# Two transformer layers: retention, differential attention, convolution, stick-breaking attention, FFNs

A Trainium2 kernel in Tile, and a series of changes to it. Each change is traced through the code, then its result is given.

The kernel keeps 256 tokens by 1024 channels transposed, as eight residual tiles `h[k]` of [128, 256], and runs every block in place on them. `Weights` streams each weight block by DMA into `rawp`, and ScalarE and VectorE split it into a high and a low part in `hip` and `lop`, so that each weight product is three matmuls accumulated in PSUM by `mm3`. Background generators in `bg` are stepped by `bg.tick()` inside `lin1`, `lin2` and `linv`, which places the attention heads, statistics and convolution between the projections. `Norm` prepares scaled inputs chunk by chunk and computes the token scale `R2`, which is applied after the matmul. Tile derives the semaphores from the tiles that each instruction reads and writes, and a tag's slots pass from tile to tile after their last accesses.

## The inputs

The reference program's inputs, by name, type and shape:

~~~text
x: float32 [1, 256, 1024]
norm_g: float32 [1, 1024]
w_in: float32 [1, 1024, 9216]
ret_norm_g: float32 [1, 1024]
ret_w_o: float32 [1, 1024, 1024]
diff_q_norm_g: float32 [1, 64]
diff_k_norm_g: float32 [1, 64]
diff_lq1: float32 [1, 64]
diff_lk1: float32 [1, 64]
diff_lq2: float32 [1, 64]
diff_lk2: float32 [1, 64]
diff_sub_norm_g: float32 [1, 1024]
diff_w_o: float32 [1, 1024, 1024]
w_out: float32 [1, 1024, 1024]
ffn1_norm_2: float32 [2, 1024]
ffn1_w_gate_2: float32 [2, 1024, 2816]
ffn1_w_up_2: float32 [2, 1024, 2816]
ffn1_w_down_2: float32 [2, 2816, 1024]
mix_norm_2: float32 [2, 1024]
ffn2_norm_2: float32 [2, 1024]
ffn2_w_gate_2: float32 [2, 1024, 2816]
ffn2_w_up_2: float32 [2, 1024, 2816]
ffn2_w_down_2: float32 [2, 2816, 1024]
conv_w_pw1_2: float32 [1, 1024, 2048]
conv_b_pw1_2: float32 [1, 2048]
conv_w_dw_2: float32 [1, 31, 1024]
conv_b_dw_2: float32 [1, 1024]
conv_ln_g_2: float32 [1, 1024]
conv_ln_b_2: float32 [1, 1024]
conv_w_pw2_2: float32 [1, 1024, 1024]
conv_b_pw2_2: float32 [1, 1024]
kv_norm_2: float32 [1024]
w_kv_2: float32 [1024, 2048]
attn_w_q_2: float32 [1, 1024, 1024]
attn_w_o_2: float32 [1, 1024, 1024]
final_norm_2: float32 [1024]
~~~

## The kernel

This version passes the check below.

~~~python
from contextlib import ExitStack
import numpy as np
import concourse.bass as bass
import concourse.tile as tile
from concourse import mybir
F32 = mybir.dt.float32
F32R = mybir.dt.float32r
AF = mybir.ActivationFunctionType
ALU = mybir.AluOpType
AX = mybir.AxisListType
P = 128
S = 256
D = 1024
KD = D // P
DFF = 2816
KF = DFF // P
FSPLIT = (0, 8, 15, 22)
TAPS = 31
PAD = TAPS - 1
EPS = 1e-6
LN_EPS = 1e-5
NEG = -1.0e30
LAM_INIT = 0.2
SLOT = KD * P
_PCOLS = [
    ("norm_g", 8), ("ret_g", 8), ("sub_g", 8), ("q_g", 1), ("k_g", 1), ("lq1", 1), ("lk1", 1),
    ("lq2", 1), ("lk2", 1), ("f1n", 16), ("mixn", 16), ("f2n", 16), ("kvn", 8), ("finn", 8),
    ("b_pw1", 16), ("b_dw", 8), ("ln_g", 8), ("ln_b", 8), ("b_pw2", 8), ("w_dw", 8 * TAPS),
]
PCOL = {}
NPC = 0
for _n, _w in _PCOLS:
    PCOL[_n] = NPC
    NPC += _w
_CCOLS = [("ident", 128), ("dist", 384), ("tri", 128), ("smask", 384), ("decay", 8 * 256)]
CCOL = {}
NCC = 0
for _n, _w in _CCOLS:
    CCOL[_n] = (NCC, _w)
    NCC += _w
class Weights:
    def __init__(self, nc, raw, hi, lo, order, ahead_dma, ahead_split):
        self.nc, self.raw, self.hi, self.lo = nc, raw, hi, lo
        self.order = order
        self.ad, self.asp = ahead_dma, ahead_split
        self.raws, self.pairs = [], []
        self.pos = 0
    def _dma(self, i):
        ap = self.order[i]
        n = ap.shape[1] * ap.shape[2]
        t = self.raw.tile([P, SLOT], F32, tag="wraw", name=f"wraw{i}")
        self.nc.sync.dma_start(out=t[:, :n], in_=ap.rearrange("p a b -> p (a b)"))
        self.raws.append(t)
    def _split(self, i):
        ap = self.order[i]
        n = ap.shape[1] * ap.shape[2]
        r = self.raws[i]
        h = self.hi.tile([P, SLOT], F32R, tag="whi", name=f"whi{i}")
        l = self.lo.tile([P, SLOT], F32R, tag="wlo", name=f"wlo{i}")
        self.nc.scalar.activation(h[:, :n], r[:, :n], AF.Copy)
        self.nc.vector.tensor_tensor(l[:, :n], r[:, :n], h.bitcast(F32)[:, :n], op=ALU.subtract)
        self.raws[i] = None
        sh = dict(a=ap.shape[1])
        self.pairs.append((
            h[:, :n].rearrange("p (a b) -> p a b", **sh), l[:, :n].rearrange("p (a b) -> p a b", **sh)
        ))
    def fill(self):
        last = len(self.order)
        while len(self.pairs) < min(self.pos + self.asp, last):
            while len(self.raws) < min(len(self.pairs) + self.ad, last):
                self._dma(len(self.raws))
            self._split(len(self.pairs))
        while len(self.raws) < min(len(self.pairs) + self.ad, last):
            self._dma(len(self.raws))
    def next(self):
        self.fill()
        w = self.pairs[self.pos]
        self.pairs[self.pos] = None
        self.pos += 1
        return w
class Rows:
    def __init__(self, gens=()):
        self.q = list(gens)
    def add(self, g):
        self.q.append(g)
    def tick(self):
        for g in list(self.q):
            try:
                next(g)
            except StopIteration:
                self.q.remove(g)
    def drain(self):
        while self.q:
            self.tick()
def block_kernel(tc, A, out, taps=None):
    nc = tc.nc
    taps = taps or {}
    es = ExitStack()
    with es:
        body(es, tc, nc, A, out, taps)
def body(es, tc, nc, A, out, taps):
    PSUM = bass.MemoryType.PSUM
    const = es.enter_context(tc.tile_pool(name="const", bufs=1))
    rawp = es.enter_context(tc.tile_pool(name="rawp", bufs=5))
    hip = es.enter_context(tc.tile_pool(name="hip", bufs=5))
    lop = es.enter_context(tc.tile_pool(name="lop", bufs=5))
    xp = es.enter_context(tc.tile_pool(name="xp", bufs=1))
    small = es.enter_context(tc.tile_pool(name="small", bufs=2))
    plin = es.enter_context(tc.tile_pool(name="plin", bufs=3, space=PSUM))
    psc = es.enter_context(tc.tile_pool(name="psc", bufs=2, space=PSUM))
    pat = es.enter_context(tc.tile_pool(name="pat", bufs=2, space=PSUM))
    psm = es.enter_context(tc.tile_pool(name="psm", bufs=1, space=PSUM))
    es.enter_context(tc.manual_schedule())
    def tap(name, t, shape):
        if name in taps:
            nc.sync.dma_start(out=taps[name], in_=t)
    w_in = A["w_in"]
    order = []
    for seg, n in (("qd", 8), ("kd", 8)):
        o = {"qd": 24, "kd": 32}[seg]
        order += [w_in[o + i] for i in range(n)]
    order += [A["w_vd"][i] for i in range(8)]
    order += [w_in[i] for i in range(0, 8)]
    order += [A["w_vr"][i] for i in range(8)]
    order += [w_in[48 + i] for i in range(8)]
    order += [w_in[16 + i] for i in range(8)]
    order += [w_in[56 + i] for i in range(8)]
    order += [w_in[64 + i] for i in range(8)]
    order += [A["w_do"][i] for i in range(8)]
    order += [A["w_ro"][i] for i in range(8)]
    order += [A["w_out"][i] for i in range(8)]
    def ffn_order(nm, l):
        o = []
        for f in range(KF):
            o += [A[nm + "g"][l, f], A[nm + "u"][l, f]]
        for n in range(KD):
            o += [A[nm + "d"][l, n][:, a:b, :] for a, b in zip(FSPLIT, FSPLIT[1:])]
        return o
    order += ffn_order("f1", 0)
    for c in range(KD):
        order += [A["w_p1"][c], A["w_p1"][8 + c]]
    order += [A["w_p2"][c] for c in range(KD)]
    order += ffn_order("f2", 0)
    order += [A["w_k"][c] for c in range(KD)]
    order += ffn_order("f1", 1)
    order += [A["w_q"][c] for c in range(4)]
    order += [A["w_v"][c] for c in range(4)]
    order += [A["w_q"][c] for c in range(4, 8)]
    order += [A["w_v"][c] for c in range(4, 8)]
    order += [A["w_ao"][c] for c in range(KD)]
    order += ffn_order("f2", 1)
    W = Weights(nc, rawp, hip, lop, order, 5, 4)
    h = [xp.tile([P, S], F32, name=f"h{k}") for k in range(KD)]
    prm = const.tile([P, NPC], F32, name="prm")
    W._dma(0)
    nc.scalar.dma_start(out=prm, in_=A["params"])
    for k in range(KD):
        (nc.scalar if k % 2 else nc.gpsimd).dma_start(out=h[k], in_=A["x"][:, k, :])
    cst = const.tile([P, 1024], F32, name="cst")
    nc.gpsimd.dma_start(out=cst, in_=A["consts"][:, 0:1024])
    def pc(name, j=0):
        c = PCOL[name] + j
        return prm[:, c:c + 1]
    def cc(name):
        o, n = CCOL[name]
        return cst[:, o:o + n]
    ident = cc("ident")
    ones = const.tile([P, P], F32, name="ones")
    nc.vector.memset(ones, 1.0)
    epst = const.tile([P, 2], F32, name="epst")
    nc.vector.memset(epst[:, 0:1], EPS)
    nc.vector.memset(epst[:, 1:2], LN_EPS)
    half = const.tile([P, 2], F32, name="half")
    nc.vector.memset(half, 0.0)
    nc.vector.memset(half[0:64, 0:1], 1.0)
    nc.vector.memset(half[64:128, 1:2], 1.0)
    ident_r = const.tile([P, P], F32R, name="ident_r")
    nc.scalar.activation(ident_r, ident, AF.Copy)
    def mm(o, l, r, start, stop, **kw):
        nc.tensor.matmul(o, l, r, start=start, stop=stop, **kw)
    def mm3(o, wh, wl, xh, xl, start, stop, **kw):
        mm(o, wh, xh, start, False, **kw)
        mm(o, wh, xl, False, False, **kw)
        mm(o, wl, xh, False, stop, **kw)
    def split(dst_hi, dst_lo, src):
        nc.scalar.activation(dst_hi, src, AF.Copy)
        nc.vector.tensor_tensor(dst_lo, src, dst_hi.bitcast(F32), op=ALU.subtract)
    xpool = {"x": xp}
    def newx(tag):
        xp = xpool[tag]
        return (
            [xp.tile([P, S], F32R, tag=f"{tag}h{k}", name=f"{tag}h{k}") for k in range(KD)],
            [xp.tile([P, S], F32R, tag=f"{tag}l{k}", name=f"{tag}l{k}") for k in range(KD)],
        )
    class Norm:
        def __init__(self, targets, stats=True):
            self.targets = targets
            self.x = [newx(t) for t, _, _ in targets]
            self.stats = stats
            self.acc = None
        def chunk(self, k):
            for (tag, gn, gj), (xh, xl) in zip(self.targets, self.x):
                g = pc(gn, gj + k)
                nc.scalar.activation(xh[k], h[k], AF.Copy, scale=g)
                nc.vector.scalar_tensor_tensor(
                    out=xl[k], in0=h[k], scalar=g, in1=xh[k].bitcast(F32),
                    op0=ALU.mult, op1=ALU.subtract)
            if not self.stats:
                return
            if k == 0:
                self.acc = small.tile([P, S], F32, tag="nacc", name="nacc")
                nc.gpsimd.tensor_tensor(self.acc, h[k], h[k], op=ALU.mult)
            elif k < KD - 1:
                sq = small.tile([P, S], F32, tag="nsq", name="nsq")
                nc.gpsimd.tensor_tensor(sq, h[k], h[k], op=ALU.mult)
                nc.gpsimd.tensor_tensor(self.acc, self.acc, sq, op=ALU.add)
            else:
                self.sq = small.tile([P, S], F32, tag="nsq7", name="nsq7")
                nc.scalar.activation(self.sq, h[k], AF.Square)
        def finish(self):
            ss = psm.tile([P, 512], F32, tag="sm", name="ss")
            for t in range(2):
                for j, src in enumerate((self.acc, self.sq)):
                    mm(ss[:, t:t + 1], src[:, t * P:(t + 1) * P], ones[:, 0:1], j == 0, j == 1)
            r = small.tile([P, 2], F32, tag="rtok", name="rtok")
            nc.scalar.activation(r, ss[:, 0:2], AF.Sqrt, scale=1.0 / D, bias=epst[:, 0:1])
            self.rtok = small.tile([P, 2], F32, tag="rtok2", name="rtok2")
            nc.vector.reciprocal(self.rtok, r)
            rb = psm.tile([P, 512], F32, tag="sm", name="rb")
            for t in range(2):
                mm(rb[:, t * P:(t + 1) * P], self.rtok[:, t:t + 1].to_broadcast([P, P]), ident, True, True)
            self.R = small.tile([P, S], F32, tag="R", name="R")
            nc.scalar.activation(self.R, rb[:, 0:S], AF.Copy)
            self.R2 = self.R[:, None, :].to_broadcast([P, 2, S])
    bg = Rows()
    def lin1(ps, xh, xl, kn=KD):
        wh, wl = W.next()
        for k in range(kn):
            mm3(ps, wh[:, k, :], wl[:, k, :], xh[k], xl[k], k == 0, k == kn - 1)
        bg.tick()
    def lin2(ps, xh, xl, late=False, mid=None):
        if late:
            ws = [W.next(), W.next()]
            for c in range(2):
                wh, wl = ws[c]
                for k in range(KD - 1):
                    mm3(ps[:, c * S:(c + 1) * S], wh[:, k, :], wl[:, k, :], xh[k], xl[k],
                        c == 0 and k == 0, False)
            if mid is not None:
                mid()
            k = KD - 1
            for c in range(2):
                wh, wl = ws[c]
                mm3(ps[:, c * S:(c + 1) * S], wh[:, k, :], wl[:, k, :], xh[k], xl[k], False, c == 1)
            bg.tick()
            bg.tick()
        else:
            for c in range(2):
                wh, wl = W.next()
                for k in range(KD):
                    mm3(ps[:, c * S:(c + 1) * S], wh[:, k, :], wl[:, k, :], xh[k], xl[k],
                        c == 0 and k == 0, c == 1 and k == KD - 1)
                bg.tick()
    def lint():
        return plin.tile([P, 512], F32, tag="lin", name="lin")
    def two(ps):
        return ps.rearrange("p (a b) -> p a b", a=2)
    def linv(xh, xl, half_i, dst, rtok, tiles):
        ps = [lint(), lint()]
        for kq in range(tiles):
            wh, wl = W.next()
            for j in range(2):
                k = kq * 2 + j
                for t in range(2):
                    ts = slice(t * P, (t + 1) * P)
                    mm3(ps[t], xh[k][:, ts], xl[k][:, ts], wh[:, j, :], wl[:, j, :],
                        k == 0, k == KD - 1)
            bg.tick()
        for t in range(2):
            nc.scalar.activation(dst[:, t, half_i * 512:(half_i + 1) * 512], ps[t], AF.Copy,
                                 scale=rtok[:, t:t + 1])
    def rsqrt_rows(ss_ps, G, scale, pool):
        r = pool.tile([P, 2 * G], F32, tag="rr", name="rr")
        nc.scalar.activation(r, ss_ps[:, 0:2 * G], AF.Sqrt, scale=scale, bias=epst[:, 0:1])
        r2 = pool.tile([P, 2 * G], F32, tag="rr2", name="rr2")
        nc.vector.reciprocal(r2, r)
        tp = psm.tile([P, 512], F32, tag="sm", name="tp")
        for t in range(2):
            nc.tensor.transpose(tp[0:G, t * P:(t + 1) * P], r2[:, t * G:(t + 1) * G], ident)
        rh = pool.tile([G, S], F32R, tag=f"rh{G}", name="rh")
        rl = pool.tile([G, S], F32R, tag=f"rl{G}", name="rl")
        nc.scalar.activation(rh, tp[0:G, 0:S], AF.Copy)
        nc.vector.tensor_tensor(rl, tp[0:G, 0:S], rh.bitcast(F32), op=ALU.subtract)
        return rh, rl
    b1 = ExitStack()
    s8 = b1.enter_context(tc.tile_pool(name="s8", bufs=8))
    at1 = b1.enter_context(tc.tile_pool(name="at1", bufs=1))
    at2 = b1.enter_context(tc.tile_pool(name="at2", bufs=2))
    def big(name, dt=F32):
        return s8.tile([P, KD, S], dt, tag="s8", name=name)
    decay = at1.tile([P, 8, 256], F32, name="decay")
    nc.gpsimd.dma_start(out=decay, in_=A["consts"][:, 1024:].rearrange("p (a b) -> p a b", a=8))
    dist_r = at1.tile([P, 384], F32R, name="dist_r")
    nc.scalar.activation(dist_r, cc("dist"), AF.Copy)
    idh = at1.tile([P, 8, P], F32R, name="idh")
    for hd in range(8):
        nc.scalar.activation(idh[:, hd, :], ident, AF.Copy, scale=2.0 ** -(hd + 1))
    sel32 = s8.tile([32, 32, 64], F32R, tag="s8", name="sel32")
    nc.scalar.activation(sel32, ident[0:32, 0:32][:, :, None].to_broadcast([32, 32, 64]), AF.Copy)
    lam = at1.tile([P, 4], F32, name="lam")
    prod = at1.tile([P, 2], F32, name="prod")
    nc.vector.tensor_tensor(prod[:, 0:1], pc("lq1"), pc("lk1"), op=ALU.mult)
    nc.vector.tensor_tensor(prod[:, 1:2], pc("lq2"), pc("lk2"), op=ALU.mult)
    lps = psm.tile([P, 512], F32, tag="sm", name="lps")
    mm(lps[:, 0:2], ones, prod, True, True)
    nc.scalar.activation(lam[:, 0:2], lps[:, 0:2], AF.Exp)
    nc.vector.tensor_tensor(lam[:, 2:3], lam[:, 1:2], lam[:, 0:1], op=ALU.subtract)
    nc.vector.tensor_scalar(lam[:, 3:4], lam[:, 2:3], LAM_INIT, None, op0=ALU.subtract)
    qg = at1.tile([P, 1], F32, name="qg")
    nc.vector.tensor_scalar(qg, pc("q_g"), 0.125, None, op0=ALU.mult)
    subg = at1.tile([P, 8], F32, name="subg")
    sg0 = PCOL["sub_g"]
    nc.vector.tensor_scalar(subg, prm[:, sg0:sg0 + 8], 1.0 - LAM_INIT, None, op0=ALU.mult)
    n0 = Norm([("x", "norm_g", 0)])
    for k in range(KD):
        n0.chunk(k)
    xh, xl = n0.x[0]
    qd, kd = big("qd"), big("kd")
    ssd = pat.tile([P, 512], F32, tag="at", name="ssd")
    first = True
    for side, dst in enumerate((qd, kd)):
        for c in range(0, 8, 2):
            ps = lint()
            if first:
                lin2(ps, xh, xl, late=True, mid=n0.finish)
                first = False
            else:
                lin2(ps, xh, xl)
            nc.vector.tensor_tensor(dst[:, c:c + 2, :], two(ps), n0.R2, op=ALU.mult)
            for j in range(2):
                sq = at2.tile([P, S], F32, tag="sq", name="sq")
                nc.gpsimd.tensor_tensor(sq, dst[:, c + j, :], dst[:, c + j, :], op=ALU.mult)
                def stat(sq=sq, g=side * 16 + 2 * (c + j)):
                    yield
                    yield
                    for t in range(2):
                        mm(ssd[:, t * 32 + g:t * 32 + g + 2], sq[:, t * P:(t + 1) * P], half, True, True)
                bg.add(stat())
    vd = big("vd").rearrange("p (t a) s -> p t (a s)", t=2)
    od = big("od")
    ctx = {}
    def qk_norm():
        yield
        yield
        yield
        ctx["rows"] = rsqrt_rows(ssd, 32, 1.0 / 64, at1)
        yield
    def dhead(hd):
        rh, rl = ctx["rows"]
        bc = pat.tile([P, 512], F32, tag="at", name="bc")
        for side in range(2):
            g0 = side * 16 + 2 * hd
            sel = sel32[:, g0:g0 + 2, :].rearrange("p a b -> p (a b)")
            for j, m in enumerate((rh, rl)):
                mm(bc[:, side * S:(side + 1) * S], sel, m, side == 0 and j == 0, side == 1 and j == 1)
        for side, (dst, g) in enumerate(((qd, qg[:, 0:1]), (kd, pc("k_g")))):
            nc.vector.scalar_tensor_tensor(
                out=dst[:, hd, :], in0=dst[:, hd, :], scalar=g, in1=bc[:, side * S:(side + 1) * S],
                op0=ALU.mult, op1=ALU.mult)
        yield
        sc = [psc.tile([P, 512], F32, tag="sc", name="sc") for _ in range(2)]
        for j in range(2):
            pr = slice(64 * j, 64 * j + 64)
            mm(sc[j][:, 0:384], idh[:, hd, :], dist_r, True, False)
            mm(sc[j][:, 0:256], qd[pr, hd, P:S], kd[pr, hd, :], False, False)
            mm(sc[j][:, 256:384], qd[pr, hd, 0:P], kd[pr, hd, 0:P], False, True)
        yield
        pt = at2.tile([P, 2, 384], F32, tag="pt", name="pt")
        st = at2.tile([P, 16], F32, tag="st", name="st")
        for j in range(2):
            for t in range(2):
                cs = slice(0, 256) if t == 0 else slice(256, 384)
                i = 2 * j + t
                nc.vector.tensor_reduce(st[:, i:i + 1], sc[j][:, cs], axis=AX.X, op=ALU.max, negate=True)
                nc.scalar.activation(pt[:, j, cs], sc[j][:, cs], AF.Exp, bias=st[:, i:i + 1],
                                     accum_out=st[:, 4 + i:5 + i])
        yield
        nc.vector.reciprocal(st[:, 8:12], st[:, 4:8])
        nc.vector.tensor_scalar(st[:, 12:14], st[:, 10:12], lam[:, 3:4], None, op0=ALU.mult)
        at = at2.tile([P, 384], F32, tag="a", name="a")
        for t in range(2):
            cs = slice(0, 256) if t == 0 else slice(256, 384)
            nc.vector.tensor_scalar(at[:, cs], pt[:, 0, cs], st[:, 8 + t:9 + t], None, op0=ALU.mult)
            nc.vector.scalar_tensor_tensor(
                out=at[:, cs], in0=pt[:, 1, cs], scalar=st[:, 12 + t:13 + t], in1=at[:, cs],
                op0=ALU.mult, op1=ALU.add)
        yield
        tp = pat.tile([P, 512], F32, tag="at", name="tp")
        nc.tensor.transpose(tp[:, 0:128], at[:, 256:384], ident)
        nc.tensor.transpose(tp[:, 128:256], at[:, 0:128], ident)
        nc.tensor.transpose(tp[:, 256:384], at[:, 128:256], ident)
        aT = at2.tile([P, 384], F32, tag="aT", name="aT")
        nc.scalar.activation(aT, tp[:, 0:384], AF.Copy)
        yield
        pv = pat.tile([P, 512], F32, tag="at", name="pv")
        es_ = slice(hd * P, (hd + 1) * P)
        mm(pv[:, 0:256], vd[:, 0, es_], aT[:, 0:256], True, False)
        mm(pv[:, 128:256], vd[:, 1, es_], aT[:, 256:384], False, True)
        nc.scalar.activation(od[:, hd, :], pv[:, 0:256], AF.Copy)
        yield
    def dgroup():
        yield from qk_norm()
        for hd in range(8):
            live.append(dhead(hd))
            yield
            yield
        ctx["d_started"] = True
    live = []
    def run_live():
        while True:
            for g in list(live):
                try:
                    next(g)
                except StopIteration:
                    live.remove(g)
            if not live and ctx.get("d_started"):
                return
            yield
    bg.add(run_live())
    bg.add(dgroup())
    for hf in range(2):
        linv(xh, xl, hf, vd, n0.rtok, 4)
    qr, kr = at1.tile([P, 4, S], F32, name="qr"), at1.tile([P, 4, S], F32, name="kr")
    for dst in (qr, kr):
        for c in range(0, 4, 2):
            ps = lint()
            lin2(ps, xh, xl)
            nc.vector.tensor_tensor(dst[:, c:c + 2, :], two(ps), n0.R2, op=ALU.mult)
    vr = big("vr").rearrange("p (t a) s -> p t (a s)", t=2)
    for hf in range(2):
        linv(xh, xl, hf, vr, n0.rtok, 4)
    bg.drain()
    orr = big("orr")
    def rhead(hd):
        pr = slice(64 * (hd % 2), 64 * (hd % 2) + 64)
        c = hd // 2
        sc = psc.tile([P, 512], F32, tag="sc", name="sc")
        mm(sc[:, 0:256], kr[pr, c, 0:P], qr[pr, c, :], True, False)
        mm(sc[:, 256:384], kr[pr, c, P:S], qr[pr, c, P:S], False, True)
        yield
        wt = at2.tile([P, 384], F32, tag="a", name="wt")
        nc.vector.tensor_tensor(wt[:, 0:256], sc[:, 0:256], decay[:, hd, :], op=ALU.mult)
        nc.vector.tensor_tensor(wt[:, 256:384], sc[:, 256:384], decay[:, hd, 0:P], op=ALU.mult)
        yield
        pv = pat.tile([P, 512], F32, tag="at", name="pv")
        es_ = slice(hd * P, (hd + 1) * P)
        mm(pv[:, 0:256], vr[:, 0, es_], wt[:, 0:256], True, False)
        mm(pv[:, 128:256], vr[:, 1, es_], wt[:, 256:384], False, True)
        nc.scalar.activation(orr[:, hd, :], pv[:, 0:256], AF.Copy)
        yield
    def head_stats(src, ss):
        for hd in range(8):
            sq = at2.tile([P, S], F32, tag="sq", name="sq")
            nc.gpsimd.tensor_tensor(sq, src[:, hd, :], src[:, hd, :], op=ALU.mult)
            yield
            for t in range(2):
                mm(ss[:, t * 8 + hd:t * 8 + hd + 1], sq[:, t * P:(t + 1) * P], ones[:, 0:1], True, True)
    def gated(src, gate, gcol, rows, dh, dl):
        rh, rl = rows
        for hd in range(8):
            bc = pat.tile([P, 512], F32, tag="at", name="bc")
            sel = ident_r[0:8, hd:hd + 1].to_broadcast([8, P])
            mm(bc[:, 0:S], sel, rh, True, False)
            mm(bc[:, 0:S], sel, rl, False, True)
            nc.vector.scalar_tensor_tensor(out=src[:, hd, :], in0=src[:, hd, :], scalar=gcol(hd), in1=bc[:, 0:S],
                                           op0=ALU.mult, op1=ALU.mult)
            nc.gpsimd.tensor_tensor(src[:, hd, :], src[:, hd, :], gate[:, hd, :], op=ALU.mult)
            yield
            split(dh[:, hd, :], dl[:, hd, :], src[:, hd, :])
    def gates(dst, func):
        for c in range(0, 8, 2):
            ps = lint()
            lin2(ps, xh, xl)
            t = at2.tile([P, 2, S], F32, tag="pt", name="gt")
            nc.vector.tensor_tensor(t, two(ps), n0.R2, op=ALU.mult)
            nc.scalar.activation(dst[:, c:c + 2, :], t, func)
    gd = big("gd")
    ssd2 = pat.tile([P, 512], F32, tag="at", name="ssd2")
    def d_stats():
        yield from head_stats(od, ssd2)
        yield
        ctx["drows"] = rsqrt_rows(ssd2, 8, 1.0 / 128, at1)
    def r_all():
        for hd in range(8):
            yield from rhead(hd)
    bg.add(d_stats())
    gates(gd, AF.Silu)
    bg.drain()
    odh, odl = big("odh", F32R), big("odl", F32R)
    bg.add(gated(od, gd, lambda hd: subg[:, hd:hd + 1], ctx["drows"], odh, odl))
    bg.add(r_all())
    gr = big("gr")
    gates(gr, AF.Silu)
    mgr = big("mgr")
    gates(mgr, AF.Sigmoid)
    bg.drain()
    ssr = pat.tile([P, 512], F32, tag="at", name="ssr")
    def r_stats():
        yield from head_stats(orr, ssr)
        yield
        ctx["rrows"] = rsqrt_rows(ssr, 8, 1.0 / 128, at1)
    bg.add(r_stats())
    mgd = big("mgd")
    gates(mgd, AF.Sigmoid)
    bg.drain()
    orh, orl = big("orh", F32R), big("orl", F32R)
    bg.add(gated(orr, gr, lambda hd: pc("ret_g", hd), ctx["rrows"], orh, orl))
    m = mgd
    odhs, odls = [odh[:, k, :] for k in range(8)], [odl[:, k, :] for k in range(8)]
    for c in range(0, 8, 2):
        ps = lint()
        lin2(ps, odhs, odls)
        nc.vector.tensor_tensor(m[:, c:c + 2, :], two(ps), mgd[:, c:c + 2, :], op=ALU.mult)
    bg.drain()
    orhs, orls = [orh[:, k, :] for k in range(8)], [orl[:, k, :] for k in range(8)]
    mh, ml = big("mh", F32R), big("ml", F32R)
    for c in range(0, 8, 2):
        ps = lint()
        lin2(ps, orhs, orls)
        t = at2.tile([P, 2, S], F32, tag="pt", name="gt")
        nc.vector.tensor_tensor(t, two(ps), mgr[:, c:c + 2, :], op=ALU.mult)
        nc.vector.tensor_tensor(t, t, m[:, c:c + 2, :], op=ALU.add)
        split(mh[:, c:c + 2, :], ml[:, c:c + 2, :], t)
    mhs, mls = [mh[:, k, :] for k in range(8)], [ml[:, k, :] for k in range(8)]
    n1 = Norm([("x", "f1n", 0)])
    for c in range(0, 8, 2):
        ps = lint()
        lin2(ps, mhs, mls, late=(c == 0))
        for j in range(2):
            nc.vector.tensor_tensor(h[c + j], ps[:, j * S:(j + 1) * S], h[c + j], op=ALU.add)
            n1.chunk(c + j)
    for k in range(KD):
        tap(f"b1_{k}", h[k], None)
    b1.close()
    def ffn(norm, nxt):
        xh, xl = norm.x[0]
        with tc.tile_pool(name="mid", bufs=1) as midp, tc.tile_pool(name="ftmp", bufs=3) as ft:
            mh, ml = [], []
            for f in range(KF):
                ps = lint()
                lin2(ps, xh, xl, late=(f == 0), mid=norm.finish if f == 0 and norm.stats else None)
                t = ft.tile([P, 2, S], F32, tag="t", name="t")
                nc.vector.tensor_tensor(t, two(ps), norm.R2, op=ALU.mult)
                sg = ft.tile([P, S], F32, tag="sg", name="sg")
                nc.scalar.activation(sg, t[:, 0, :], AF.Silu)
                mf = ft.tile([P, S], F32, tag="mf", name="mf")
                nc.vector.tensor_tensor(mf, sg, t[:, 1, :], op=ALU.mult)
                a = midp.tile([P, S], F32R, name=f"mh{f}")
                b = midp.tile([P, S], F32R, name=f"ml{f}")
                split(a, b, mf)
                mh.append(a)
                ml.append(b)
            for n in range(KD):
                ps = lint()
                for f0, f1 in zip(FSPLIT, FSPLIT[1:]):
                    wh, wl = W.next()
                    for f in range(f0, f1):
                        k = f - f0
                        mm3(ps[:, 0:S], wh[:, k, :], wl[:, k, :], mh[f], ml[f], f == 0, f == KF - 1)
                nc.vector.scalar_tensor_tensor(out=h[n], in0=ps[:, 0:S], scalar=0.5, in1=h[n],
                                               op0=ALU.mult, op1=ALU.add)
                nxt(n)
    def conv(norm, nxt):
        xh, xl = norm.x[0]
        with tc.tile_pool(name="cv", bufs=1) as cv, tc.tile_pool(name="ct", bufs=3) as ct:
            glu = [cv.tile([P, PAD + S], F32, name=f"glu{c}") for c in range(KD)]
            y = [cv.tile([P, S], F32, name=f"y{c}") for c in range(KD)]
            for c in range(KD):
                nc.gpsimd.memset(glu[c][:, 0:PAD], 0.0)
            w0 = PCOL["w_dw"]
            def tap_w(c, j):
                o = w0 + c * TAPS + j
                return prm[:, o:o + 1]
            mean = psc.tile([P, 512], F32, tag="sc", name="mean")
            om = cv.tile([P, P], F32, name="om")
            nc.vector.memset(om, 1.0 / D)
            def conv_chunk(c):
                nc.vector.tensor_scalar(y[c], glu[c][:, 0:S], tap_w(c, 0), pc("b_dw", c),
                                        op0=ALU.mult, op1=ALU.add)
                for j in range(1, TAPS):
                    nc.vector.scalar_tensor_tensor(out=y[c], in0=glu[c][:, j:j + S], scalar=tap_w(c, j), in1=y[c],
                                                   op0=ALU.mult, op1=ALU.add)
                    if j % 4 == 3:
                        yield
                mm(mean[:, 0:S], om, y[c], c == 0, c == KD - 1)
            def conv_all():
                for c in range(KD):
                    while c >= ctx["glu"]:
                        yield
                    yield from conv_chunk(c)
            ctx["glu"] = 0
            bg.add(conv_all())
            for c in range(KD):
                ps = lint()
                lin2(ps, xh, xl, late=(c == 0), mid=norm.finish if c == 0 else None)
                t = ct.tile([P, 2, S], F32, tag="t", name="t")
                nc.vector.tensor_tensor(t, two(ps), norm.R2, op=ALU.mult)
                sg = ct.tile([P, S], F32, tag="sg", name="sg")
                nc.scalar.activation(sg, t[:, 1, :], AF.Sigmoid, bias=pc("b_pw1", 8 + c))
                nc.vector.scalar_tensor_tensor(out=glu[c][:, PAD:], in0=t[:, 0, :], scalar=pc("b_pw1", c), in1=sg,
                                               op0=ALU.add, op1=ALU.mult)
                ctx["glu"] = c + 1
            bg.drain()
            mn = ct.tile([P, S], F32, tag="mn", name="mn")
            nc.scalar.activation(mn, mean[:, 0:S], AF.Copy)
            var = psc.tile([P, 512], F32, tag="sc", name="var")
            for c in range(KD):
                nc.vector.tensor_tensor(y[c], y[c], mn, op=ALU.subtract)
                sq = ct.tile([P, S], F32, tag="sq", name="sq")
                nc.scalar.activation(sq, y[c], AF.Square)
                for t in range(2):
                    mm(var[:, t:t + 1], sq[:, t * P:(t + 1) * P], ones[:, 0:1],
                       c == 0 and t == 0, c == KD - 1 and t == 1)
            r = ct.tile([P, 4], F32, tag="lr", name="lr")
            nc.scalar.activation(r[:, 0:2], var[:, 0:2], AF.Sqrt, scale=1.0 / D, bias=epst[:, 1:2])
            nc.vector.reciprocal(r[:, 2:4], r[:, 0:2])
            rb = psm.tile([P, 512], F32, tag="sm", name="rb")
            for t in range(2):
                mm(rb[:, t * P:(t + 1) * P], r[:, 2 + t:3 + t].to_broadcast([P, P]), ident, True, True)
            zh, zl = newx("x")
            for c in range(KD):
                nc.vector.tensor_tensor(y[c], y[c], rb[:, 0:S], op=ALU.mult)
                z = ct.tile([P, S], F32, tag="z", name="z")
                nc.scalar.activation(z, y[c], AF.Silu, scale=pc("ln_g", c), bias=pc("ln_b", c))
                split(zh[c], zl[c], z)
            for c in range(0, KD, 2):
                ps = lint()
                lin2(ps, zh, zl, late=(c == 0))
                for j in range(2):
                    n = c + j
                    nc.vector.scalar_tensor_tensor(out=h[n], in0=ps[:, j * S:(j + 1) * S], scalar=pc("b_pw2", n),
                                                   in1=h[n], op0=ALU.add, op1=ALU.add)
                    nxt(n)
    xpool["y"] = es.enter_context(tc.tile_pool(name="yp", bufs=1))
    n2 = Norm([("x", "mixn", 0)])
    ffn(n1, n2.chunk)
    for k in range(KD):
        tap(f"f1_{k}", h[k], None)
    n3 = Norm([("y", "f2n", 0)])
    conv(n2, n3.chunk)
    for k in range(KD):
        tap(f"cv_{k}", h[k], None)
    n4 = Norm([("x", "f1n", 8), ("y", "kvn", 0)])
    ffn(n3, n4.chunk)
    for k in range(KD):
        tap(f"f2_{k}", h[k], None)
    kvp = es.enter_context(tc.tile_pool(name="kvp", bufs=1))
    kt = kvp.tile([P, KD, S], F32, name="kt")
    kvh, kvl = n4.x[1]
    for c in range(0, KD, 2):
        ps = lint()
        lin2(ps, kvh, kvl, late=(c == 0), mid=n4.finish if c == 0 else None)
        nc.vector.tensor_tensor(kt[:, c:c + 2, :], two(ps), n4.R2, op=ALU.mult)
    kv_rtok = kvp.tile([P, 2], F32, name="kv_rtok")
    nc.vector.tensor_copy(kv_rtok, n4.rtok)
    n4.stats = False
    n5 = Norm([("x", "mixn", 8)])
    ffn(n4, n5.chunk)
    for k in range(KD):
        tap(f"l1f1_{k}", h[k], None)
    with tc.tile_pool(name="sa", bufs=1) as sa, tc.tile_pool(name="sb", bufs=2) as sb:
        qt = sa.tile([P, KD, S], F32, name="qt")
        vt = sa.tile([P, 2, D], F32, name="vt")
        ntri = sa.tile([P, P], F32, name="ntri")
        nc.vector.tensor_scalar(ntri, cc("tri"), -1.0, None, op0=ALU.mult)
        nones = sa.tile([P, P], F32, name="nones")
        nc.vector.memset(nones, -1.0)
        smask = sa.tile([P, 384], F32R, name="smask")
        nc.scalar.activation(smask, cc("smask"), AF.Copy)
        xpool["o"] = sa
        oh, ol = newx("o")
        wts = {}
        def shead(hd):
            pr = slice(64 * (hd % 2), 64 * (hd % 2) + 64)
            c = hd // 2
            z = psc.tile([P, 512], F32, tag="sc", name="z")
            mm(z[:, 0:384], ident_r, smask, True, False)
            mm(z[:, 0:256], kt[pr, c, 0:P], qt[pr, c, :], False, False)
            mm(z[:, 256:384], kt[pr, c, P:S], qt[pr, c, P:S], False, True)
            yield
            e = sb.tile([P, 384], F32, tag="e", name="e")
            nc.scalar.activation(e, z[:, 0:384], AF.Abs)
            nc.scalar.activation(e, e, AF.Exp, scale=-1.0)
            nc.scalar.activation(e, e, AF.Ln, bias=1.0)
            sp = sb.tile([P, 384], F32, tag="sp", name="sp")
            nc.vector.scalar_tensor_tensor(out=sp, in0=z[:, 0:384], scalar=0.0, in1=e, op0=ALU.max, op1=ALU.add)
            yield
            kw = dict(skip_group_check=True)
            mm(z[:, 0:256], ntri, sp[:, 0:256], False, False, **kw)
            mm(z[:, 128:256], nones, sp[:, 256:384], False, False, **kw)
            mm(z[:, 256:384], ntri, sp[:, 256:384], False, True, **kw)
            yield
            wt = sa.tile([P, 384], F32, tag="wt", bufs=10, name="wt")
            nc.scalar.activation(wt, z[:, 0:384], AF.Exp)
            wts[hd] = wt
        pvs = {}
        def spv(c):
            pv = pat.tile([P, 512], F32, tag="at", name="pv")
            for j in range(2):
                hd = 2 * c + j
                ds_ = slice(hd * 64, hd * 64 + 64)
                pr = slice(64 * j, 64 * j + 64)
                wt = wts.pop(hd)
                mm(pv[pr, 0:256], vt[:, 0, ds_], wt[:, 0:256], True, False)
                mm(pv[pr, 128:256], vt[:, 1, ds_], wt[:, 256:384], False, True)
            of = sb.tile([P, S], F32, tag="of", name="of")
            nc.vector.tensor_copy(of, pv[:, 0:256])
            split(oh[c], ol[c], of)
        def heads(cs):
            for c in cs:
                while c >= ctx["q"]:
                    yield
                a, b = shead(2 * c), shead(2 * c + 1)
                for _ in range(4):
                    for g in (a, b):
                        try:
                            next(g)
                        except StopIteration:
                            pass
                    yield
        def pvgen(cs, hf):
            for c in cs:
                while ctx["v"] <= hf or 2 * c + 1 not in wts:
                    yield
                yield
                spv(c)
                yield
        ctx["q"], ctx["v"] = 0, 0
        bg.add(heads(range(8)))
        bg.add(pvgen(range(4), 0))
        xh5, xl5 = n5.x[0]
        for hf in range(2):
            for c in range(4 * hf, 4 * hf + 4, 2):
                ps = lint()
                lin2(ps, xh5, xl5, late=(c == 0), mid=n5.finish if c == 0 else None)
                nc.vector.scalar_tensor_tensor(out=qt[:, c:c + 2, :], in0=two(ps), scalar=0.125, in1=n5.R2,
                                               op0=ALU.mult, op1=ALU.mult)
                ctx["q"] = c + 2
            linv(kvh, kvl, hf, vt, kv_rtok, 4)
            ctx["v"] = hf + 1
            if hf == 1:
                bg.add(pvgen(range(4, 8), 1))
        bg.drain()
        n6 = Norm([("x", "f2n", 8)])
        for c in range(0, KD, 2):
            ps = lint()
            lin2(ps, oh, ol, late=(c == 0))
            for j in range(2):
                n = c + j
                nc.vector.tensor_tensor(h[n], ps[:, j * S:(j + 1) * S], h[n], op=ALU.add)
                n6.chunk(n)
    for k in range(KD):
        tap(f"sa_{k}", h[k], None)
    n7 = Norm([])
    ffn(n6, n7.chunk)
    n7.finish()
    with tc.tile_pool(name="fin", bufs=2) as fin:
        for k in range(KD):
            o = fin.tile([P, S], F32, tag="o", bufs=4, name="o")
            nc.vector.scalar_tensor_tensor(out=o, in0=h[k], scalar=pc("finn", k), in1=n7.R,
                                           op0=ALU.mult, op1=ALU.mult)
            (nc.sync if k % 2 else nc.scalar).dma_start(out=out[:, k, :], in_=o)
def _const_table():
    c = np.zeros((P, NCC), np.float32)
    def put(name, a):
        o, n = CCOL[name]
        c[:, o:o + n] = a.reshape(P, n)
    p = np.arange(P)[:, None]
    put("ident", np.eye(P, dtype=np.float32))
    k = np.arange(S)[None, :]
    dist = P + p - k
    dist = np.where(dist >= 0, -dist.astype(np.float64), -(2.0 ** 110))
    put("dist", np.concatenate([dist, dist[:, P:]], 1))
    q = np.arange(P)[None, :]
    put("tri", (p >= q).astype(np.float32))
    sm = np.where(p < q, 0.0, NEG)
    put("smask", np.concatenate([sm, np.zeros((P, P)), sm], 1))
    lg = np.log1p(-np.exp2(-5.0 - np.arange(8, dtype=np.float64)))
    n = np.arange(S)[None, :]
    dec = np.zeros((P, 8, 256))
    for hd in range(8):
        rel = n - p
        dec[:, hd] = np.where(rel >= 0, np.exp(np.maximum(rel, 0) * lg[hd]), 0.0) * 0.125
    put("decay", dec)
    return c
def _lay(w):
    k, n = w.shape[-2:]
    lead = w.shape[:-2]
    w = w.reshape(*lead, k // P, P, n // P, P)
    return np.moveaxis(w, [-4, -3, -2, -1], [-2, -3, -4, -1])
def _lay_v(w):
    return w.reshape(4, 2, P, 2, 512).transpose(3, 0, 2, 1, 4).reshape(8, P, 2, 512)
def _lay_down(w):
    return w.reshape(2, KF, P, KD, P).transpose(0, 3, 2, 1, 4)
def _cols(v):
    return np.asarray(v).reshape(-1, P).T
def layout(inp):
    g = {k: np.asarray(v) for k, v in inp.items()}
    A = {}
    A["x"] = g["x"].reshape(S, KD, P).transpose(2, 1, 0)
    w = g["w_in"][0]
    A["w_in"] = _lay(w)
    A["w_vr"] = _lay_v(w[:, 1024:2048])
    A["w_vd"] = _lay_v(w[:, 5120:6144])
    A["w_do"] = _lay(g["diff_w_o"][0])
    A["w_ro"] = _lay(g["ret_w_o"][0])
    A["w_out"] = _lay(g["w_out"][0])
    for a, b in (("f1", "ffn1"), ("f2", "ffn2")):
        A[a + "g"] = _lay(g[b + "_w_gate_2"])
        A[a + "u"] = _lay(g[b + "_w_up_2"])
        A[a + "d"] = _lay_down(g[b + "_w_down_2"])
    A["w_p1"] = _lay(g["conv_w_pw1_2"][0])
    A["w_p2"] = _lay(g["conv_w_pw2_2"][0])
    A["w_k"] = _lay(g["w_kv_2"][:, :D])
    A["w_v"] = _lay_v(g["w_kv_2"][:, D:])
    A["w_q"] = _lay(g["attn_w_q_2"][0])
    A["w_ao"] = _lay(g["attn_w_o_2"][0])
    prm = np.zeros((P, NPC), np.float32)
    def put(name, a):
        prm[:a.shape[0], PCOL[name]:PCOL[name] + a.shape[1]] = a
    put("norm_g", _cols(g["norm_g"]))
    put("ret_g", _cols(g["ret_norm_g"]))
    put("sub_g", _cols(g["diff_sub_norm_g"]))
    for nm, src in (("q_g", "diff_q_norm_g"), ("k_g", "diff_k_norm_g")):
        put(nm, np.concatenate([g[src][0], g[src][0]])[:, None])
    for nm in ("lq1", "lk1", "lq2", "lk2"):
        put(nm, g["diff_" + nm][0][:, None])
    put("f1n", _cols(g["ffn1_norm_2"]))
    put("mixn", _cols(g["mix_norm_2"]))
    put("f2n", _cols(g["ffn2_norm_2"]))
    put("kvn", _cols(g["kv_norm_2"]))
    put("finn", _cols(g["final_norm_2"]))
    put("b_pw1", _cols(g["conv_b_pw1_2"]))
    put("b_dw", _cols(g["conv_b_dw_2"]))
    put("ln_g", _cols(g["conv_ln_g_2"]))
    put("ln_b", _cols(g["conv_ln_b_2"]))
    put("b_pw2", _cols(g["conv_b_pw2_2"]))
    put("w_dw", g["conv_w_dw_2"][0].reshape(TAPS, KD, P).transpose(2, 1, 0).reshape(P, KD * TAPS))
    A["params"] = prm
    A["consts"] = _const_table()
    return {k: np.ascontiguousarray(v) for k, v in A.items()}
def kernel(**inputs):
    import concourse.bacc as _bacc
    from concourse.bass_utils import run_bass_kernel_spmd as _run
    nc = _bacc.Bacc("TRN2", target_bir_lowering=False, num_devices=1)
    arrays, args = {}, {}
    for name, a in layout(inputs).items():
        arrays[f"in_{name}_dram"] = a
        args[name] = nc.dram_tensor(f"in_{name}_dram", a.shape, mybir.dt.from_np(a.dtype), kind="ExternalInput").ap()
    out = nc.dram_tensor("out_0_dram", (P, KD, S), F32, kind="ExternalOutput").ap()
    with tile.TileContext(nc) as tc:
        block_kernel(tc, args, out)
    r = _run(nc, [arrays], core_ids=[0])
    return np.ascontiguousarray(r.results[0]["out_0_dram"].transpose(2, 1, 0)).reshape(1, S, D)
~~~

## The check

Each version is built for the chip and then run in the instruction-level simulator with its race detector on. The run must end, and the outputs must be finite and agree with the reference within bounds. A version can fail by a data race (a PSUM bank conflict among them), a semaphore race, a deadlock, NaN or inf, wrong values, a read of memory that it has not written, or a refusal by the build. The simulator fills memory that was never written with NaN and refuses most reads of bytes that still belong to an earlier tile. Tile gives a tile its slot at its first write; tiles of one tag take their slots in the order in which the code first writes them, while other ready work may be reordered; a deadlock over slots is found when the kernel is built.

## Change 1, to the kernel above

~~~diff
--- before.py
+++ after.py
@@ -305,7 +305,7 @@
     idh = at1.tile([P, 8, P], F32R, name="idh")
     for hd in range(8):
         nc.scalar.activation(idh[:, hd, :], ident, AF.Copy, scale=2.0 ** -(hd + 1))
-    sel32 = s8.tile([32, 32, 64], F32R, tag="s8", name="sel32")
+    sel32 = at1.tile([32, 32, 64], F32R, name="sel32")
     nc.scalar.activation(sel32, ident[0:32, 0:32][:, :, None].to_broadcast([32, 32, 64]), AF.Copy)
     lam = at1.tile([P, 4], F32, name="lam")
     prod = at1.tile([P, 2], F32, name="prod")
@@ -481,7 +481,7 @@
         for c in range(0, 8, 2):
             ps = lint()
             lin2(ps, xh, xl)
-            t = at2.tile([P, 2, S], F32, tag="pt", name="gt")
+            t = at2.tile([P, 2, S], F32, tag="gt", name="gt")
             nc.vector.tensor_tensor(t, two(ps), n0.R2, op=ALU.mult)
             nc.scalar.activation(dst[:, c:c + 2, :], t, func)
     gd = big("gd")
~~~

The change moves `sel32` from `s8` to a tile of its own in `at1`, and gives the temporary of `gates` its own tag "gt" in `at2`. Two things are to be checked: whether the eight slots of `s8` still serve its tiles in first-write order, and whether all pools open together fit in a partition with the enlarged `at1` and `at2`.

Without `sel32`, tag "s8" serves sixteen tiles. The first eight written are `qd`, `kd`, `vd`, `od`, `vr`, `gd`, `odh`, `odl`; the next eight are `gr`, `orr`, `mgr`, `mgd`, `orh`, `orl`, `mh`, `ml`. Each later tile follows the last read of the one eight places before it: `dhead` is drained before `gr`, `gated(od, ...)` and `r_all` are drained before `mgd`, and the loop into `m` reads `odh` and `odl` before `mh`. Eight slots serve.

The Trainium skill's SBUF page leaves about 208 KiB usable per partition. Open together are `const` 6.5 KiB, the three weight pools 60, `xp` 24, `small` 8, `s8` 64 and `at1`, which holds 26 before the change. `sel32` adds 32·64·4 bytes, 8 KiB, while `s8` keeps its eight slots, so with the small tiles about 196.6 KiB are taken and about 11.4 remain. `at2` holds two slots each of "sq" 1, "pt" 3, "st" 0.0625, "a" 1.5, "aT" 1.5 and now "gt" 2 KiB: 18.125 KiB. Even without "gt" it needs 14.125. `at2` has no room.

Verdict: the build refuses it.

Result: the version was refused by the build.

~~~text
ValueError: Not enough space for pool "at2" with 18.125 kb per partition, max_allocated=0 in MemoryType.SB. There was 11 kb per partition left
  Pool allocated at kernel.py:298
  line 862, in kernel: block_kernel(tc, args, out)
  line 99, in block_kernel: with es:
~~~

## Change 2, to the kernel above

~~~diff
--- before.py
+++ after.py
@@ -619,8 +619,8 @@
                 sq = ct.tile([P, S], F32, tag="sq", name="sq")
                 nc.scalar.activation(sq, y[c], AF.Square)
                 for t in range(2):
-                    mm(var[:, t:t + 1], sq[:, t * P:(t + 1) * P], ones[:, 0:1],
-                       c == 0 and t == 0, c == KD - 1 and t == 1)
+                    mm(var[:, t:t + 1], sq[:, t * P:(t + 1) * P], ones[:, 0:1], c == 0, c == KD - 1,
+                       skip_group_check=True)
             r = ct.tile([P, 4], F32, tag="lr", name="lr")
             nc.scalar.activation(r[:, 0:2], var[:, 0:2], AF.Sqrt, scale=1.0 / D, bias=epst[:, 1:2])
             nc.vector.reciprocal(r[:, 2:4], r[:, 0:2])
~~~

The change starts and stops the `var` sums separately for each of the two columns, and passes `skip_group_check=True`. Two things are to be checked: whether column 0 of `var` keeps its written bits from its first matmul until its second, across the start on column 1, and whether both columns hold all eight chunks when the Sqrt into `r` reads them.

For c = 0 the loop issues two starting matmuls into one bank: t = 0 into column 0, then t = 1 into column 1. Both write all 128 partitions. The Trainium skill's PSUM page states that a starting matmul clears the written bits of the whole 2 KiB bank on the quadrants it writes, leaving the data alone. The start on column 1 therefore clears the bits that the first matmul set on column 0. At c = 1, t = 0 there is no start, and column 0's bit is clear, so the matmul overwrites the sum of chunk 0.

From then on column 0's bit is set, and chunks 2 to 7 add to chunk 1. Column 1 was never cleared after its own start and holds all eight chunks. The Sqrt into `r` thus reads seven chunks for tokens 0 to 127: the squares of channels 0 to 127 are missing while `scale=1.0 / D` still divides by 1024. `skip_group_check=True` lets the pattern through. The layer norm of those tokens is scaled by a wrong deviation, and the error flows through `zh` and `zl` into `h`.

Verdict: it gives wrong values.

Result: the version gave wrong values.

~~~text
output 0 (1, 256, 1024): relative error 1.101e-01 (under 2e-2 is asked for); farthest at (0, 113, 343): -8.995927810668945 for -43.82106399536133
~~~

## Change 3, to the kernel above

~~~diff
--- before.py
+++ after.py
@@ -305,7 +305,7 @@
     idh = at1.tile([P, 8, P], F32R, name="idh")
     for hd in range(8):
         nc.scalar.activation(idh[:, hd, :], ident, AF.Copy, scale=2.0 ** -(hd + 1))
-    sel32 = s8.tile([32, 32, 64], F32R, tag="s8", name="sel32")
+    sel32 = at1.tile([32, 32, 64], F32R, name="sel32")
     nc.scalar.activation(sel32, ident[0:32, 0:32][:, :, None].to_broadcast([32, 32, 64]), AF.Copy)
     lam = at1.tile([P, 4], F32, name="lam")
     prod = at1.tile([P, 2], F32, name="prod")
~~~

The change allocates `sel32` as a tile of its own in `at1` instead of in a slot of tag "s8". Two things are to be checked: whether the pools open during the first block fit in a partition with `at1` larger and `s8` still at eight slots, and whether the later tiles of `s8` find free slots in first-write order without `sel32`.

The pools open together in the first block are `const`, `rawp`, `hip`, `lop`, `xp`, `small`, `s8`, `at1` and `at2`. `const` takes 6.5 KiB, mostly `prm` (390 columns) and `cst` (1024 columns). The weight pools take three times five slots of 4 KiB, 60 KiB. `xp` holds eight `h` tiles and sixteen split tiles of 1 KiB, 24 KiB; `small` takes 8, and `s8` takes eight slots of 8 KiB, 64 KiB.

`at1` held 26 KiB: `decay` 8, `qr` and `kr` 8, `idh` 4, four row tiles 4, `dist_r` 1.5, `rr` and `rr2` 0.5. `sel32` has 32·64 four-byte elements per partition, 8 KiB, so `at1` becomes 34. With the small tiles the sum is about 196.6 KiB, and of the 208 KiB usable about 11.4 remain. `at2` needs two slots of 1 + 3 + 0.0625 + 1.5 + 1.5 KiB, 14.125 KiB. It does not fit.

In "s8" sixteen tiles remain on eight slots, and at most eight are live at once, as with `odh`, `odl`, `orr`, `gr`, `mgr`, `mgd`, `orh`, `orl`. That place holds, but `at2` cannot be placed.

Verdict: the build refuses it.

Result: the version was refused by the build.

~~~text
ValueError: Not enough space for pool "at2" with 14.125 kb per partition, max_allocated=0 in MemoryType.SB. There was 11 kb per partition left
  Pool allocated at kernel.py:298
  line 862, in kernel: block_kernel(tc, args, out)
  line 99, in block_kernel: with es:
~~~

## Change 4, to the kernel above

~~~diff
--- before.py
+++ after.py
@@ -481,7 +481,7 @@
         for c in range(0, 8, 2):
             ps = lint()
             lin2(ps, xh, xl)
-            t = at2.tile([P, 2, S], F32, tag="pt", name="gt")
+            t = at2.tile([P, 2, S], F32, tag="gt", name="gt")
             nc.vector.tensor_tensor(t, two(ps), n0.R2, op=ALU.mult)
             nc.scalar.activation(dst[:, c:c + 2, :], t, func)
     gd = big("gd")
~~~

The change gives the temporary `t` in `gates` its own tag "gt" in `at2` instead of sharing "pt". Two things are to be checked: whether the two added slots fit in a partition beside all other pools open in the first block, and whether each "gt" slot is reused only after the activation into `dst` has read it.

A "gt" tile is `[P, 2, S]` in F32, 2 KiB per partition, and `at2` has `bufs=2`, so the tag adds 4 KiB. The "pt" slots stay at 3 KiB because `dhead` allocates `[P, 2, 384]`. `at2` becomes two slots of 1 + 3 + 0.0625 + 1.5 + 1.5 + 2 KiB, 18.125 KiB. The other open pools take `const` 6.5, weights 60, `xp` 24, `small` 8, `s8` 64 and `at1` 26, together with the small tiles about 188.6 KiB. The Trainium skill's SBUF page gives about 208 KiB usable, so about 19.4 KiB remain and 18.125 fit.

`gates` runs four times with four trips, sixteen "gt" tiles on two slots. In each trip `nc.vector.tensor_tensor(t, two(ps), n0.R2, op=ALU.mult)` writes `t`, and `nc.scalar.activation(dst[:, c:c + 2, :], t, func)` is its only reader. The third tile's first write waits for the first tile's release, which depends on that activation, already issued two trips earlier. No later "gt" write feeds it, so no circle arises. The final loop's `t` still uses "pt", whose `dhead` tiles were drained long before.

Verdict: it passes the check.

Result: the version passed the check.
